# A change to a kernel

A Trainium2 kernel in Tile for eight cores. Each change is traced through the code before it is run; then its result is given, and at the end why.

## The inputs

From the reference program:

~~~python
D_MODEL = 2048
BATCH = 1
SEQ = 256
DEPTH = 1
CHUNK = 64
Q_BLOCK = 128
N_BRANCH = 3
D_RNN = D_MODEL // 2
N_RNN_BLOCKS = 8
RNN_BLOCK = D_RNN // N_RNN_BLOCKS
CONV_WIDTH = 4
LRU_C = 8.0
N_HEADS = 8
HEAD_DIM = 128
D_ATTN = N_HEADS * HEAD_DIM
D_POOL = D_MODEL // 2
POOL_WINDOWS = (2, 4, 8, 16)
N_POOL_GROUPS = 4
POOL_GROUP = D_POOL // N_POOL_GROUPS
D_FF = ((-(-8 * D_MODEL // 3) + 255) // 256) * 256
NORM_EPS = 1e-6
IN_SIZES = (D_RNN, D_RNN, D_ATTN, D_ATTN, D_ATTN, N_HEADS, D_POOL, N_BRANCH * D_MODEL)
D_IN = D_RNN * 2 + D_ATTN * 3 + N_HEADS + D_POOL + N_BRANCH * D_MODEL
kernel_name = "hybrid_rglru_fox_pool_block"
_drawn_inputs = setup_float32
def setup_float32(seed: int = 0) -> dict:
    key = jax.random.key(0)
    ks = jax.random.split(key, 24)
    f32 = jnp.float32
    nrm = lambda k, shape, s: jax.random.normal(k, shape, f32) * s
    a8 = jax.random.uniform(ks[10], (DEPTH, D_RNN), f32, 0.9, 0.999)
    a = a8 ** (1.0 / LRU_C)
    lru_lambda = jnp.log(a) - jnp.log1p(-a)
    return {
        "x": jax.random.normal(ks[0], (BATCH, SEQ, D_MODEL), f32),
        "g_mix": 1.0 + nrm(ks[1], (DEPTH, D_MODEL), 0.05),
        "w_in": nrm(ks[2], (DEPTH, D_MODEL, D_IN), D_MODEL ** -0.5),
        "b_forget": jax.random.uniform(ks[3], (DEPTH, N_HEADS), f32, 1.0, 4.0),
        "conv_w": nrm(ks[4], (DEPTH, CONV_WIDTH, D_RNN), CONV_WIDTH ** -0.5),
        "conv_b": nrm(ks[5], (DEPTH, D_RNN), 0.02),
        "w_rg": nrm(ks[6], (DEPTH, N_RNN_BLOCKS, RNN_BLOCK, RNN_BLOCK), RNN_BLOCK ** -0.5),
        "b_rg": nrm(ks[7], (DEPTH, D_RNN), 0.02),
        "w_ig": nrm(ks[8], (DEPTH, N_RNN_BLOCKS, RNN_BLOCK, RNN_BLOCK), RNN_BLOCK ** -0.5),
        "b_ig": nrm(ks[9], (DEPTH, D_RNN), 0.02),
        "lru_lambda": lru_lambda,
        "w_pool": nrm(ks[11], (DEPTH, N_POOL_GROUPS, POOL_GROUP, POOL_GROUP), POOL_GROUP ** -0.5),
        "pool_scale": 1.0 + nrm(ks[12], (DEPTH, D_POOL), 0.1),
        "w_branch_rnn": nrm(ks[13], (DEPTH, D_RNN, D_MODEL), D_RNN ** -0.5),
        "w_branch_attn": nrm(ks[14], (DEPTH, D_ATTN, D_MODEL), D_ATTN ** -0.5),
        "w_branch_pool": nrm(ks[15], (DEPTH, D_POOL, D_MODEL), D_POOL ** -0.5),
        "w_out": nrm(ks[16], (DEPTH, D_MODEL, D_MODEL), D_MODEL ** -0.5),
        "g_ffn": 1.0 + nrm(ks[17], (DEPTH, D_MODEL), 0.05),
        "w_ffn_in": nrm(ks[18], (DEPTH, D_MODEL, 2 * D_FF), D_MODEL ** -0.5),
        "w_ffn_out": nrm(ks[19], (DEPTH, D_FF, D_MODEL), D_FF ** -0.5),
        "g_final": 1.0 + nrm(ks[20], (D_MODEL,), 0.05),
    }
def setup_float32(seed=0):
    import zlib
    import numpy as np
    out = dict(_drawn_inputs(seed))
    spreads = {}
    factors = {'b_rg': 63.911, 'b_ig': 40.289}
    for name, (base, spread) in spreads.items():
        noise = np.random.default_rng([zlib.crc32(name.encode()), seed]).standard_normal(out[name].shape)
        drawn = base * np.exp(spread * noise) if base else spread * noise
        out[name] = __import__('jax').numpy.asarray(drawn.astype(out[name].dtype))
    for name, factor in factors.items():
        out[name] = (out[name] * factor).astype(out[name].dtype)
    return out
def setup_inputs():
    return {k: jnp.asarray(v).astype(jnp.bfloat16) for k, v in setup_float32(0).items()}
~~~

## The kernel

This version passes the check below. Parts that the changes do not touch are left out, as marked.

~~~python
import concourse.bass as bass
from concourse import mybir
from concourse.replica_groups import get_cc_xor_peer_info
BF = mybir.dt.bfloat16
F32 = mybir.dt.float32
ALU = mybir.AluOpType
AF = mybir.ActivationFunctionType
AX = mybir.AxisListType
ENG = mybir.EngineType
CORES = ("core_a", "core_b", "hbm")
D, S, FF = 2048, 256, 5632
FPC = FF // 8
KB = D // 128
EPS = 1e-6
OFF_RX, OFF_RY, OFF_Q, OFF_K, OFF_V, OFF_F, OFF_P, OFF_G = 0, 1024, 2048, 3072, 4096, 5120, 5128, 6152
R_CW, R_CB, R_BR, R_BI, R_LAM, R_PS, R_GF, R_GO = 0, 4, 5, 6, 7, 8, 9, 11
NROW = 13
def input_shard_spec():
    return {
        "b_forget": (None, CORES),
        "conv_w": (None, None, CORES),
        "conv_b": (None, CORES),
# ... lines 23 to 37 left out
def kernel(tc, ins, outs):
# ... lines 39 to 44 left out
    with ExitStack() as es:
        sb = es.enter_context(tc.sbuf_pool(name="sb", bufs=1))
        wk = es.enter_context(tc.sbuf_pool(name="wk", bufs=2))
        ps = es.enter_context(tc.psum_pool(name="ps", bufs=5))
        pq = es.enter_context(tc.psum_pool(name="pq", bufs=3))
        def PS(shape, name, dt=F32):
            return ps.tile(shape, dt, name=name, tag="mm")
        def PQ(shape, name, dt=F32):
            return pq.tile(shape, dt, name=name, tag="sm")
        def st(shape, dt, name, tag=None):
            return sb.tile(shape, dt, name=name, tag=tag or name)
        es.enter_context(tc.manual_schedule(engines={ENG.PE, ENG.DVE, ENG.Activation, ENG.Pool, ENG.SP}))
        V, A, G, T = nc.vector, nc.scalar, nc.gpsimd, nc.tensor
        G4 = [(0, 64), (64, 64), (128, 64), (192, 64)]
        GO = [(0, 128), (128, 80), (208, 48)]
        ysrc = [st([128, S], BF, f"ysrc{b}") for b in range(3)]
        xb = st([128, 10240], BF, "xb")
        yall = [xb[:, b * 2048:(b + 1) * 2048].rearrange("p (r t) -> p r t", r=8) for b in range(3)]
        msrc = [st([128, 2, n], BF, f"msrc{i}") for i, (t0, n) in enumerate(G4)]
        mall = [xb[:, 6144 + i * 1024:7168 + i * 1024].rearrange("p (r j t) -> p r j t", r=8, j=2) for i in range(4)]
        xsrc = [st([128, n + 1], F32, f"xsrc{i}") for i, (t0, n) in enumerate(G4)]
        xallb = st([128, 4, 8, 65], F32, "xallb")
        xall = [xallb[:, i] for i in range(4)]
        acts = [st([128, 2, 256], BF, "act0")]
        act1 = st([128, 2, 2, 128], BF, "act1")
        acts += [act1[:, 0], act1[:, 1]]
        act2 = st([128, 2, 128], BF, "act2")
        acts += [act2[:, 0:1], act2[:, 1:2]]
        actt = st([64, S], BF, "actt")
        tall = st([128, 8, S], BF, "tall")
        aall = [v.rearrange("p (r j t) -> p r j t", r=8, j=j)
                for j, v in ((2, xb[:, 0:4096]), (2, xb[:, 4096:6144]), (2, xb[:, 6144:8192]),
                             (1, xb[:, 8192:9216]), (1, xb[:, 9216:10240]))]
        fsrc = [st([n, 129], F32, f"fsrc{i}") for i, (t0, n) in enumerate(GO)]
        fall = [st([n, 8, 129], F32, f"fall{i}") for i, (t0, n) in enumerate(GO)]
        x1 = st([128, 2, S], BF, "x1")
        bR = st([128, 2, 4 + S], BF, "bR")
# ... lines 82 to 85 left out
        V.memset(bR[:, :, 0:4], 0.0)
        shared = [bR, bQ, bV, bF, xb, tall] + [xallb] + fall
        onesq = st([128, 128], BF, "onesq")
        G.memset(onesq[:], 1.0)
        onesb = onesq[:, 0:1]
        identb = st([128, 128], BF, "identb")
        G.affine_select(out=identb[:], in_=onesq[:], pattern=[[-1, 128]], compare_op=ALU.is_equal,
                        fill=0.0, base=0, channel_multiplier=1)
        NSEM = 6 + 3 + 4 + 4 + 4 + 3
        cc = es.enter_context(tc.collective(replica_groups=[list(range(8))], shared_outs=[t[:] for t in shared], sems=NSEM))
        semi = iter(range(NSEM))
        def gather(dst, src, pat="R p f -> S p R f", after=None):
            s = cc.sems[next(semi)]
            if after is not None:
                hold(G.memset(pen[:], 0.0), after)
            cc.remote_dma_broadcast_einops(dst, src, remote_sem=s, repeat=pat)
            cc.wait_inc(s, 16, acquire=[dst])
        def a2a(dst, src, pat="R p S f -> S p R f"):
            s = cc.sems[next(semi)]
            cc.remote_dma_broadcast_einops(dst, src, remote_sem=s, rearrange=pat)
            cc.wait_inc(s, 16, acquire=[dst])
        pen = st([128, 1], F32, "pen")
        def hold(i, after):
            tc.add_manual_dep(i.ins, after.ins.name,
                              mybir.DependencyInfo(mybir.DependencyClass.Sync, mybir.DependencyReason.DATA), reason="pace")
        xt = st([128, 2, D], BF, "xt")
        big = []
        def load(t, src, pace=True, depth=4):
            i = nc.sync.dma_start(out=t, in_=src)
            if not pace:
                return
            if len(big) >= 6:
                hold(i, big[-depth])
            big.append(i)
# ... lines 120 to 122 left out
        A.dma_start(out=gmv[0:16, :], in_=ins["g_mix"][0].rearrange("(k p) -> k p", p=128))
        HD = D // 2
# ... lines 125 to 136 left out
        def w_block(name, off, t=None, depth=4):
            if t is None:
                t = st([128, KB, 256], BF, name)
            for k in range(0, KB, 4):
                load(t[:, k:k + 4, :], w_in[:, k:k + 4, bass.ds(off, 256)], depth=depth)
            return t
        w_R = w_block("w_R", par_sp * (OFF_RY - OFF_RX) + pair * 256 + OFF_RX)
        w_g = st([128, 3, KB, 256], BF, "w_g", "a2")
        w_gs = [w_g[:, b] for b in range(3)]
        w_block(None, pid_sp * 256 + OFF_G, w_gs[0], 5)
        wrg = st([128, 128], BF, "wrg")
        wig = st([128, 128], BF, "wig")
        load(wrg[:], ins["w_rg"][0, 0], False)
        load(wig[:], ins["w_ig"][0, 0], False)
        load(bFs[:], w_in[:, bass.ds(pid_sp * 2, 2), OFF_F:OFF_F + 8], False)
        w_Q = w_block("w_Q", par_sp * (OFF_K - OFF_Q) + pair * 256 + OFF_Q)
        w_V = st([128, KB, 260], BF, "w_V")
# ... lines 154 to 156 left out
        w_pl = st([128, 2, 128], BF, "w_pl")
        load(w_pl[:], ins["w_pool"][0, 0].rearrange("(k p) c -> p k c", p=128), False)
        w_block(None, pid_sp * 256 + OFF_G + 2 * D, w_gs[2])
        wb = []
# ... lines 161 to 168 left out
            load(wo[:, k:k + 4, :], wov[:, k:k + 4, :], depth=3 if k < 12 else 4)
        xo = st([128, 2, 256], BF, "xo")
        w_fi = ins["w_ffn_in"][0].rearrange("(k p) (g c) -> p k g c", p=128, g=2)
        def load_fi(t, a, n, kn, k0=0, k1=KB):
            for k in range(k0, k1, kn):
                for gu in range(2):
                    load(t[:, k:k + kn, gu, :], w_fi[:, k:k + kn, gu, bass.ds(pid_sp * FPC + a, n)], depth=(4, 2, 2 + gu, 4)[k // 4] if a == 0 else 4 if k < 6 else 6 if k < 10 else 8)
        wtab = st([128, 8], F32, "wtab")
        for g, w in enumerate((2.0, 4.0, 8.0, 16.0)):
            G.memset(wtab[:, 2 * g:2 * g + 2], w)
        tp1 = st([128, 16], F32, "tp1")
        G.iota(tp1[:], pattern=[[1, 16]], base=1, channel_multiplier=0, allow_small_or_imprecise_dtypes=True)
        sp1 = st([128, 1], F32, "sp1")
        G.iota(sp1[:], pattern=[[1, 1]], base=1, channel_multiplier=1, allow_small_or_imprecise_dtypes=True)
        tmt = st([128, 256], F32, "tmt")
        G.iota(tmt[:], pattern=[[1, 256]], base=0, channel_multiplier=-1, allow_small_or_imprecise_dtypes=True)
        ones = st([128, 128], F32, "ones")
        G.memset(ones[:], 1.0)
        ident = st([128, 128], F32, "ident")
        G.affine_select(out=ident[:], in_=ones[:], pattern=[[-1, 128]], compare_op=ALU.is_equal,
                        fill=0.0, base=0, channel_multiplier=1)
        neghalf = st([128, 2], F32, "neghalf")
        G.memset(neghalf[:], -0.5)
        for r, n in ((R_BR, "b_rg"), (R_BI, "b_ig"), (R_PS, "pool_scale")):
            G.dma_start(out=vec[r:r + 1, :], in_=ins[n][:])
        G.dma_start(out=vec[R_GF:R_GF + 2, :], in_=ins["g_ffn"][0].rearrange("(k p) -> k p", p=128))
        G.dma_start(out=vec[R_GO:R_GO + 2, :], in_=ins["g_final"][:].rearrange("(k p) -> k p", p=128))
        G.dma_start(out=vec[R_LAM:R_LAM + 1, :], in_=ins["lru_lambda"][:])
        G.dma_start(out=vec[R_CW:R_CW + 4, :], in_=ins["conv_w"][0])
        G.dma_start(out=vec[R_CB:R_CB + 1, :], in_=ins["conv_b"][:])
        bfg = st([128, 1], BF, "bfg")
        G.dma_start(out=bfg[:], in_=ins["b_forget"][0].partition_broadcast(128))
        zer = st([128, 512], BF, "zer", "hh0")
        V.memset(zer[:], 0.0)
        ss = st([128, 4], F32, "ss")
        junk = st([128, D], BF, "junk")
        hT = st([128, KB, S], BF, "hT")
        warm = PQ([128, 128], "warm")
        def warmup(n):
            for _ in range(n):
                T.matmul(warm[:], onesq[:], onesq[:], start=True, stop=True)
        wsel = st([128, 1], F32, "wsel")
        V.tensor_copy(wsel[:], wtab[:, bass.ds(pid_dve, 1)])
        nwsel = st([128, 1], F32, "nwsel")
        V.tensor_scalar(out=nwsel[:], in0=wsel[:], scalar1=-1.0, scalar2=None, op0=ALU.mult)
        iw = st([128, 1], F32, "iw")
        V.reciprocal(iw[:], wsel[:])
        icnt = st([128, 256], F32, "icnt")
        V.tensor_scalar(out=icnt[:, 0:16], in0=tp1[:], scalar1=wsel[:], scalar2=None, op0=ALU.min)
        V.reciprocal(icnt[:, 0:16], icnt[:, 0:16])
        nc0 = st([128, 1], F32, "nc0")
        V.tensor_scalar(out=nc0[:], in0=sp1[:], scalar1=wsel[:], scalar2=-1.0, op0=ALU.min, op1=ALU.mult)
        V.tensor_scalar(out=icnt[:, 16:256], in0=tmt[:, 16:256], scalar1=0.0, scalar2=iw[:], op0=ALU.mult, op1=ALU.add)
        band = st([128, 256], F32, "band")
        V.tensor_scalar(out=band[:], in0=tmt[:], scalar1=0.0, scalar2=None, op0=ALU.is_ge)
        warmup(21)
        gmx = st([128, 16], F32, "gmx")
        def ssq(h, a):
            A.activation(junk[:, a * HD:(a + 1) * HD], xt[:, h, a * HD:(a + 1) * HD], AF.Square,
                         accum_out=ss[:, 2 * a + h:2 * a + h + 1])
# ... lines 229 to 232 left out
        for h, o in ((0, 0), (0, 1), (0, 2), (0, 3), (1, 0), (1, 1), (1, 2), (1, 3)):
            pt = pts[h, o] = (PQ if (h, o) == (1, 3) else PS)([128, 4, 128], "pt", BF)
            for kk in range(4):
                k = o * 4 + kk
                T.transpose(pt[:, kk, :], xt[:, h, k * 128:(k + 1) * 128], identb[:])
            if (h, o) == (0, 0):
                vp = PQ([128, 16], "vp")
                T.matmul(vp[:], gmv[:], identb[:, 0:16], start=True, stop=True)
                V.tensor_copy(gmx[:], vp[:])
        def hT_evac(h, o):
            dst = hT[:, o * 4:o * 4 + 4, h * 128:(h + 1) * 128]
            if (h, o) != (1, 3):
                V.tensor_tensor(out=dst, in0=pts[h, o][:], in1=gmx[:, o * 4:o * 4 + 4].unsqueeze(2).to_broadcast([128, 4, 128]), op=ALU.mult)
            else:
                for kk in range(4):
                    A.activation(dst[:, kk], pts[h, o][:, kk, :], AF.Copy, scale=gmx[:, 12 + kk:13 + kk])
        for h, o in ((0, 0), (0, 1), (1, 0), (1, 1), (0, 2), (1, 2)):
            hT_evac(h, o)
        rs1 = st([128, 2], F32, "rs1")
        V.tensor_tensor(out=rs1[:], in0=ss[:, 0:2], in1=ss[:, 2:4], op=ALU.add)
        V.tensor_scalar(out=rs1[:], in0=rs1[:], scalar1=1.0 / D, scalar2=EPS, op0=ALU.mult, op1=ALU.add)
        G.tensor_tensor(out=rs1[:], in0=rs1[:], in1=neghalf[:], op=ALU.pow)
        hT_evac(0, 3)
        hT_evac(1, 3)
        wA = st([128, KB, 2, 256], BF, "wA", "xt")
        load_fi(wA, 0, 256, 4, 0, 12)
        def split(dst, src):
            V.tensor_copy(dst[:, 0], src)
            V.tensor_tensor(out=dst[:, 1], in0=src, in1=dst[:, 0], op=ALU.subtract)
        def bcol(t):
            return t.to_broadcast([128, 128])
        rsh = st([128, 2, 2], BF, "rsh")
        split(rsh, rs1[:])
        V.tensor_copy(xo[:], xt[:, :, bass.ds(pid_dve * 256, 256)])
        V.scalar_tensor_tensor(out=band[:], in0=tmt[:], scalar=wsel[:], in1=band[:], op0=ALU.is_lt, op1=ALU.mult)
        B0 = st([128, 256], BF, "B0")
        V.tensor_copy(B0[:, 128:256], band[:, 128:256])
        V.scalar_tensor_tensor(out=B0[:, 0:128], in0=ident[:], scalar=nc0[:], in1=band[:, 0:128],
                               op0=ALU.mult, op1=ALU.add)
        bf32 = st([128, 1], F32, "bf32")
        V.tensor_copy(bf32[:], bfg[:])
        def proj(w, a, name):
            p = PS([128, S], name)
            for k in range(KB):
                T.matmul(p[:], w[:, k, a:a + 128], hT[:, k, :], start=(k == 0), stop=(k == KB - 1))
            return p
        def tokmajor(w, width, p, h):
            for k in range(KB):
                T.matmul(p, hT[:, k, h * 128:(h + 1) * 128], w[:, k, 0:width], start=(k == 0), stop=(k == KB - 1))
        gt = st([128, 2, 3, S], BF, "gt")
        def gate(b, j):
            p_g = proj(w_gs[b], j * 128, "p_g")
            z = wk.tile([128, S], F32, name="z")
            V.tensor_tensor(out=z[:], in0=p_g[:], in1=rbc[:], op=ALU.mult)
            return z
        def gate_act(b, j, z):
            A.activation(gt[:, j, b, :], z[:], AF.Tanh, scale=0.5)
        def swap(dst, src):
            sem = cc.sems[next(semi)]
            for arm in tc.SwitchCoreId([ENG.Pool]):
                peer = get_cc_xor_peer_info(arm.logical, 1, node_id_4=arm.node_id_4)
                cc.remote_dma(dst, src, remote_sem=sem, pid=peer.peer_pid, routing_id=peer.peer_routing_id,
                              dma_engine_mask=peer.peer_dma_mask)
                cc.wait_inc(sem, peer.peer_dma_mask.bit_count(), acquire=[dst])
        p_R = PQ([128, 2, S], "p_R")
        T.matmul(p_R[:].rearrange("p j t -> p (j t)"), identb[:], zer[:], start=True, stop=False)
        KO = list(range(KB))
        for k in KO:
            for j in range(2):
                T.matmul(p_R[:, j, :], w_R[:, k, j * 128:(j + 1) * 128], hT[:, k, :], start=False, stop=(k == KO[-1] and j == 1))
        p_g00 = PS([128, S], "p_g")
        for k in range(6):
            T.matmul(p_g00[:], w_gs[0][:, k, 0:128], hT[:, k, :], start=(k == 0), stop=False)
        p_b = PQ([128, S], "p_b")
        for h in range(2):
            for i in range(2):
                T.matmul(p_b[:, h * 128:(h + 1) * 128], bcol(rsh[:, i, h:h + 1]), identb[:], start=(i == 0), stop=(i == 1))
        for k in range(6, KB):
            T.matmul(p_g00[:], w_gs[0][:, k, 0:128], hT[:, k, :], start=False, stop=(k == KB - 1))
        rbc = st([128, S], F32, "rbc")
        V.tensor_copy(rbc[:], p_b[:])
        rb1 = rbc[:].unsqueeze(1)
        sR = st([128, 1, S], BF, "sR")
        V.tensor_tensor(out=sR[:], in0=p_R[:, bass.ds(1 - par, 1), :], in1=rb1, op=ALU.mult)
        swap(bR[:, 1, 4:4 + S], sR[:, 0, :])
        V.tensor_tensor(out=bR[:, 0:1, 4:4 + S], in0=p_R[:, bass.ds(par, 1), :], in1=rb1, op=ALU.mult)
        vp2 = PQ([128, NROW], "vp2")
        T.matmul(vp2[:], vec[:], identb[:, 0:NROW], start=True, stop=True)
        cst = st([128, NROW], F32, "cst")
        V.tensor_copy(cst[:], vp2[:])
        B1 = st([128, 128], BF, "B1")
        V.scalar_tensor_tensor(out=B1[:], in0=ident[:], scalar=nwsel[:], in1=band[:, 0:128],
                               op0=ALU.mult, op1=ALU.add)
        def cc1(i):
            return cst[:, i:i + 1]
        tiny = st([128, 12], F32, "tiny")
        def tn(i):
            return tiny[:, i:i + 1]
        A.activation(tn(0), cc1(R_LAM), AF.Abs)
        A.activation(tn(1), tn(0), AF.Exp, scale=-1.0)
        gather(bF[:], bFs[:].rearrange("p k c -> p (k c)"))
        V.tensor_scalar(out=tn(2), in0=tn(1), scalar1=1.0, scalar2=None, op0=ALU.add)
        A.activation(tn(3), tn(2), AF.Ln)
        A.preload_act_table_set("exp_and_others")
        z00 = wk.tile([128, S], F32, name="z")
        V.tensor_tensor(out=z00[:], in0=p_g00[:], in1=rbc[:], op=ALU.mult)
        gate_act(0, 0, z00)
        V.tensor_scalar(out=tn(4), in0=tn(2), scalar1=-1.0, scalar2=None, op0=ALU.add)
        V.tensor_scalar(out=tn(6), in0=cc1(R_LAM), scalar1=0.0, scalar2=None, op0=ALU.min)
        V.tensor_scalar(out=tn(5), in0=tn(4), scalar1=0.0, scalar2=None, op0=ALU.is_equal)
        V.tensor_scalar(out=tn(9), in0=cc1(R_BR), scalar1=0.5, scalar2=None, op0=ALU.mult)
        V.tensor_tensor(out=tn(4), in0=tn(4), in1=tn(5), op=ALU.add)
        V.tensor_scalar(out=tn(10), in0=cc1(R_BI), scalar1=0.5, scalar2=None, op0=ALU.mult)
        V.reciprocal(tn(4), tn(4))
        ls4, lsm4, hbr, hbi = tn(7), tn(8), tn(9), tn(10)
        u = st([128, S], F32, "u")
        u1 = u[:].unsqueeze(1)
        def conv(k):
            if k == 0:
                V.tensor_scalar(out=u1, in0=bR[:, bass.ds(par, 1), 1:1 + S], scalar1=cc1(R_CW), scalar2=cc1(R_CB), op0=ALU.mult, op1=ALU.add)
            else:
                V.scalar_tensor_tensor(out=u1, in0=bR[:, bass.ds(par, 1), 1 + k:1 + k + S], scalar=cc1(R_CW + k), in1=u1,
                                       op0=ALU.mult, op1=ALU.add)
        conv(0)
        V.scalar_tensor_tensor(out=tn(3), in0=tn(3), scalar=tn(4), in1=tn(5), op0=ALU.mult, op1=ALU.add)
        conv(1)
        V.tensor_tensor(out=tn(3), in0=tn(3), in1=tn(1), op=ALU.mult)
        conv(2)
        V.tensor_tensor(out=tn(6), in0=tn(6), in1=tn(3), op=ALU.subtract)
        conv(3)
        V.tensor_scalar(out=tn(7), in0=tn(6), scalar1=4.0, scalar2=None, op0=ALU.mult)
        V.tensor_scalar(out=tn(8), in0=tn(6), scalar1=-4.0, scalar2=None, op0=ALU.mult)
# ... lines 365 to 369 left out
        g1 = st([128, S], F32, "g1")
        gg = g1[:].unsqueeze(1)
        V.tensor_tensor(out=gg, in0=ry, in1=ry, op=ALU.mult)
        V.tensor_scalar(out=gg, in0=gg, scalar1=0.044715, scalar2=1.0, op0=ALU.mult, op1=ALU.add)
        V.tensor_tensor(out=gg, in0=gg, in1=ry, op=ALU.mult)
        tri = st([128, 128], BF, "tri")
        G.affine_select(out=tri[:], in_=onesq[:], pattern=[[1, 128]], compare_op=ALU.is_ge,
                        fill=0.0, base=0, channel_multiplier=-1)
        maskn = st([128, 128], BF, "maskn")
        G.memset(maskn[:], 0.0)
        G.affine_select(out=maskn[:], in_=maskn[:], pattern=[[-1, 128]], compare_op=ALU.is_ge,
                        fill=-1e30, base=0, channel_multiplier=1)
        gate_act(0, 1, z01)
        p_Q = PS([128, 2, S], "p_Q")
        for j in range(2):
            for k in range(KB):
                T.matmul(p_Q[:, j, :], w_Q[:, k, j * 128:(j + 1) * 128], hT[:, k, :], start=(k == 0), stop=(k == KB - 1))
                if j == 1 and k == 6:
                    p_ri = PQ([128, 2, S], "p_ri")
                    T.matmul(p_ri[:, 0, :], wrg[:], ub[:], start=True, stop=True)
                    T.matmul(p_ri[:, 1, :], wig[:], ub[:], start=True, stop=True)
        tr = st([128, S], F32, "tr")
        ti = st([128, S], F32, "ti")
# ... lines 393 to 400 left out
        iu = st([128, S], F32, "iu")
        V.scalar_tensor_tensor(out=iu[:], in0=ti[:], scalar=1.0, in1=u[:], op0=ALU.add, op1=ALU.mult)
        V.scalar_tensor_tensor(out=gg, in0=gg, scalar=1.0, in1=ry, op0=ALU.add, op1=ALU.mult)
        sQ = st([128, 1, S], BF, "sQ")
        QS = 128.0 ** -0.25
        V.scalar_tensor_tensor(out=sQ[:], in0=p_Q[:, bass.ds(1 - par, 1), :], scalar=QS, in1=rb1, op0=ALU.mult, op1=ALU.mult)
        swap(bQ[:, 1, :], sQ[:, 0, :])
        V.scalar_tensor_tensor(out=bQ[:, 0:1, :], in0=p_Q[:, bass.ds(par, 1), :], scalar=QS, in1=rb1, op0=ALU.mult, op1=ALU.mult)
        a2 = st([128, S], F32, "a2t")
        V.tensor_tensor(out=a2[:], in0=aa[:], in1=aa[:], op=ALU.mult)
        V.scalar_tensor_tensor(out=a2[:], in0=a2[:], scalar=1.0, in1=th[:], op0=ALU.add, op1=ALU.mult)
        V.tensor_scalar(out=a2[:], in0=a2[:], scalar1=2.0 ** -60, scalar2=None, op0=ALU.max)
        A.activation(a2[:], a2[:], AF.Ln)
        A.activation(a2[:], a2[:], AF.Exp, scale=0.5)
        V.tensor_tensor(out=iu[:], in0=iu[:], in1=a2[:], op=ALU.mult)
        fl = st([128, 2], F32, "fl")
        for h in range(2):
            p_v = PS([128, 257], "p_v")
            tokmajor(w_V, 257, p_v[:], h)
            A.activation(bV[:, 0, h, :], p_v[:, 0:256], AF.Copy, scale=rs1[:, h:h + 1])
            V.tensor_scalar(out=fl[:, h:h + 1], in0=p_v[:, 256:257], scalar1=rs1[:, h:h + 1], scalar2=bf32[:],
                            op0=ALU.mult, op1=ALU.add)
        swap(bV[:, 1], bV[:, 0])
        fa = st([128, 2], F32, "fa")
# ... lines 425 to 428 left out
        V.tensor_scalar(out=fm[:], in0=fl[:], scalar1=-1.0, scalar2=0.0, op0=ALU.mult, op1=ALU.max)
# ... lines 430 to 433 left out
        V.tensor_tensor(out=fl[:], in0=fm[:], in1=fa[:], op=ALU.add)
# ... lines 435 to 438 left out
        V.scalar_tensor_tensor(out=ysrc[0][:], in0=g1[:], scalar=0.125, in1=hh[:], op0=ALU.mult, op1=ALU.mult)
# ... lines 440 to 445 left out
        def g11(k0, k1):
            for k in range(k0, k1):
                T.matmul(p_g[:], w_gs[1][:, k, 128:256], hT[:, k, :], start=(k == 0), stop=(k == KB - 1))
        g11(0, 4)
        for h in range(2):
            nk = h + 1
            sc = PQ([128, nk, 128], f"sc{h}")
            for kb in range(nk):
                T.matmul(sc[:, kb, :], qT[:, 0, h * 128:(h + 1) * 128], kT[:, 0, kb * 128:(kb + 1) * 128], start=True, stop=False)
                for j in range(kb + 1):
                    for i in range(2):
                        T.matmul(sc[:, kb, :], bcol(flh[:, i, j:j + 1]), (tri if j == kb else onesq)[:], start=False,
                                 stop=(kb != h and j == kb and i == 1))
                if kb == h:
                    T.matmul(sc[:, kb, :], identb[:], maskn[:], start=False, stop=True)
            if h == 1:
                vt = st([128, 1, 2, 128], BF, "vt")
                ut = st([128, 1, 2, 256], BF, "ut")
                V.tensor_copy(ut[:], bV[:, bass.ds(1 - par, 1), :, :])
                V.tensor_copy(vt[:], bV[:, bass.ds(par, 1), :, bass.ds(par * 128, 128)])
            V.tensor_reduce(out=mx[:, h:h + 1], in_=sc[:], axis=AX.XY, op=ALU.max, negate=True)
            A.activation(prob[:, h:h + nk, :], sc[:], AF.Exp, bias=mx[:, h:h + 1], accum_out=rs[:, h:h + 1])
        A.preload_act_table_set("silu_and_others")
        def normalize(h):
            pr = prob[:, h:2 * h + 1, :]
            V.reciprocal(rs[:, h:h + 1], rs[:, h:h + 1])
            V.tensor_scalar(out=pr, in0=pr, scalar1=rs[:, h:h + 1], scalar2=None, op0=ALU.mult)
        normalize(0)
        z10 = wk.tile([128, S], F32, name="z")
        V.tensor_tensor(out=z10[:], in0=p_g10[:], in1=rbc[:], op=ALU.mult)
        normalize(1)
        gate_act(1, 0, z10)
        g11(4, 11)
        p_g20 = PS([128, S], "p_g")
        def g20(k0, k1):
            for k in range(k0, k1):
                T.matmul(p_g20[:], w_gs[2][:, k, 0:128], hT[:, k, :], start=(k == 0), stop=(k == KB - 1))
        pws = []
        for c in range(2):
            pw = PQ([128, S], "pw")
            T.matmul(pw[:], ut[:, 0, 0, c * 128:(c + 1) * 128], B0[:], start=True, stop=False)
            T.matmul(pw[:, 128:256], ut[:, 0, 1, c * 128:(c + 1) * 128], B1[:], start=False, stop=True)
            pws.append(pw)
        ptp = PQ([128, 3, 128], "ptp", BF)
        for i in range(3):
            T.transpose(ptp[:, i, :], prob[:, i, :], identb[:])
            if i == 0:
                g11(11, 15)
# ... lines 494 to 498 left out
        for c in range(2):
            V.tensor_tensor(out=pooled[:, c, :], in0=pws[c][:], in1=icnt[:], op=ALU.mult)
        p_o = PQ([128, S], "p_o")
        T.matmul(p_o[:, 0:128], vt[:, 0, 0, :], pT[:, 0, :], start=True, stop=True)
        T.matmul(p_o[:, 128:256], vt[:, 0, 0, :], pT[:, 1, :], start=True, stop=False)
        T.matmul(p_o[:, 128:256], vt[:, 0, 1, :], pT[:, 2, :], start=False, stop=True)
        V.tensor_scalar(out=ysrc[1][:], in0=p_o[:], scalar1=0.5, scalar2=None, op0=ALU.mult)
        gather(yall[1], ysrc[1][:])
        for i, (t0, n) in enumerate(G4):
            G.memset(xsrc[i][:, n:n + 1], 0.0)
        g20(4, 8)
        p_yc = PQ([128, S], "p_yc")
        for c in range(2):
            T.matmul(p_yc[:], w_pl[:, c, :], pooled[:, c, :], start=(c == 0), stop=(c == 1))
        V.tensor_scalar(out=ysrc[2][:], in0=p_yc[:], scalar1=cc1(R_PS), scalar2=0.5, op0=ALU.mult, op1=ALU.mult)
        gather(yall[2], ysrc[2][:])
        g20(8, KB)
        z0 = wk.tile([128, S], F32, name="z")
        V.tensor_tensor(out=z0[:], in0=p_g[:], in1=rbc[:], op=ALU.mult)
        gate_act(1, 1, z0)
        z20 = wk.tile([128, S], F32, name="z")
        V.tensor_tensor(out=z20[:], in0=p_g20[:], in1=rbc[:], op=ALU.mult)
# ... lines 521 to 523 left out
        for i, (t0, n) in enumerate(G4):
            pb = PS([128, 2, 3, n], "pb")
            for b in range(3):
                for j in range(2):
# ... lines 528 to 530 left out
            m3 = wk.tile([128, 2, 3, n], F32, name="m3")
            V.scalar_tensor_tensor(out=m3[:].rearrange("p j b t -> p (j b) t"),
                                   in0=gt[:, :, :, t0:t0 + n].rearrange("p j b t -> p (j b) t"), scalar=1.0,
                                   in1=pb[:].rearrange("p j b t -> p (j b) t"), op0=ALU.add, op1=ALU.mult)
            V.tensor_tensor(out=m3[:, :, 0, :], in0=m3[:, :, 0, :], in1=m3[:, :, 1, :], op=ALU.add)
            V.tensor_tensor(out=msrc[i][:], in0=m3[:, :, 0, :], in1=m3[:, :, 2, :], op=ALU.add)
            gather(mall[i], msrc[i][:], "R p j f -> S p R j f")
        sqs = [st([128, 3, 64], BF, f"sq{i}") for i in range(2)]
        for t in sqs:
            V.memset(t[:], 0.0)
        def send_x1(i):
            t0, n = G4[i]
            p_s = PQ([128, 1], "p_s")
            for j in range(2):
                T.matmul(p_s[:], sqs[i % 2][:, j:j + 2, :].rearrange("p j t -> p (j t)"), onesb, start=(j == 0), stop=(j == 1))
            V.tensor_copy(xsrc[i][0:n, n:n + 1], p_s[0:n, :])
            gather(xall[i], xsrc[i][:])
        def late_weights(after):
            n = len(big)
            load_fi(wA, 0, 256, 4, 12, KB)
            hold(big[n], after)
        for i, (t0, n) in enumerate(G4):
            px = PS([128, 2, n], "px")
            h, o = t0 // 128, t0 % 128
            for j in range(2):
                T.matmul(px[:, j, :], xo[:, h, j * 128:(j + 1) * 128], identb[:, o:o + n], start=True, stop=False)
                for k in range(KB):
                    T.matmul(px[:, j, :], wo[:, k, j * 128:(j + 1) * 128], mall[i][:, k // 2, k % 2, :],
                             start=False, stop=(k == KB - 1))
                    if i > 0 and j == 1 and k == 5:
                        send_x1(i - 1)
            A.activation(sqs[i % 2][:, 0:2, :], px[:], AF.Square)
            for j in range(2):
# ... lines 564 to 566 left out
            if i == 1:
                late_weights(v)
        wB = st([128, KB, 2, 448], BF, "wB", "a2")
        load_fi(wB, 256, 448, 2)
        nB = len(big)
        wfv = ins["w_ffn_out"][0].rearrange("(r q) c -> q r c", r=8)
        wfo = []
        for c2, tg in enumerate(("w_R", "w_Q")):
            t = st([128, 8, 2, 256], BF, f"wfo{c2}", tg)
            for c in range(2):
                r0 = (2 * c2 + c) * 128
                hs = 4 + 4 * c2
                for h in range(0, 8, hs):
                    load(t[:, h:h + hs, c, :], wfv[r0:r0 + 128, h:h + hs, :], depth=6)
            wfo.append(t)
        wf2 = st([128, 12, 256], BF, "wf2", "w_V")
        for e in range(2):
            load(wf2[e * 64:(e + 1) * 64, 8:12, :], wfv[640:704, e::2, :], depth=6)
        for h in range(0, 8, 4):
            load(wf2[:, h:h + 4, :], wfv[512:640, h:h + 4, :], depth=6)
        rbc2 = st([128, S], F32, "rbc2", "u")
        r2s = {}
        def rstd2(i):
            t0, m = G4[i]
            r2 = wk.tile([128, 1], F32, name="r2")
            V.tensor_reduce(out=r2[:], in_=xall[i][:, :, m:m + 1], axis=AX.XY, op=ALU.add)
            V.tensor_scalar(out=r2[:], in0=r2[:], scalar1=1.0 / D, scalar2=EPS, op0=ALU.mult, op1=ALU.add)
            G.tensor_tensor(out=r2[:], in0=r2[:], in1=neghalf[:, 0:1], op=ALU.pow)
            r2s[i] = r2
        dgs = {}
        def diag2(i):
            m = G4[i][1]
            dgs[i] = wk.tile([128, 2, 1], BF, name="dg")
            split(dgs[i], r2s[i][:])
        def rbcast(i):
            t0, m = G4[i]
            p_r = PQ([128, m], "p_r")
            for e in range(2):
                T.matmul(p_r[:], bcol(dgs[i][:, e, :]), identb[:, 0:m], start=(e == 0), stop=(e == 1))
            V.tensor_copy(rbc2[:, t0:t0 + m], p_r[:])
        def xk(k, g0, g1):
            return xallb[:, g0:g1, k // 2, (k % 2) * 32:(k % 2 + 1) * 32].bitcast(BF)
        def ffn_mm(p, w, k, g0, g1):
            T.matmul(p.rearrange("p (g t) -> p g t", t=64), w, xk(k, g0, g1), start=(k == 0), stop=(k == KB - 1))
        def finish(pg, pu, j, g0, g1):
            n, t0 = (g1 - g0) * 64, g0 * 64
            zt = wk.tile([128, 2, n], F32, name=f"zt{n}", tag="zt")
            V.tensor_tensor(out=zt[:, 0, :], in0=pg, in1=rbc2[:, t0:t0 + n], op=ALU.mult)
            V.tensor_tensor(out=zt[:, 1, :], in0=pu, in1=rbc2[:, t0:t0 + n], op=ALU.mult)
            sg = wk.tile([128, n], F32, name=f"sg{n}", tag="sg")
            A.activation(sg[:], zt[:, 0, :], AF.Silu)
            if j in (2, 3):
                V.tensor_tensor(out=act1[:, :, j - 2, :], in0=sg[:].rearrange("p (h t) -> p h t", h=2),
                                in1=zt[:, 1, :].rearrange("p (h t) -> p h t", h=2), op=ALU.mult)
                return
            dst = acts[0][:, j, t0:t0 + n] if j < 2 else act2[:, t0 // 128, :]
            V.tensor_tensor(out=dst, in0=sg[:], in1=zt[:, 1, :], op=ALU.mult)
        def chunk(w, jj, g0, g1):
            pf = PS([128, 2, (g1 - g0) * 64], "pf")
            for gu in range(2):
                for k in range(KB):
                    ffn_mm(pf[:, gu, :], w[:, k, gu, jj * 128:(jj + 1) * 128], k, g0, g1)
            return pf[:, 0, :], pf[:, 1, :]
        def ffn_k(i, k0, k1):
            for k in range(k0, k1):
                for j in range(2):
                    for gu in range(2):
                        T.matmul(pfs[i, j][gu], wA[:, k, gu, j * 128:(j + 1) * 128], xk(k, i, i + 1).rearrange("p g t -> p (g t)"),
                                 start=False, stop=(k == KB - 1 and gu == 1))
        def ffn_a(i):
            if i > 0:
                diag2(i - 1)
            rstd2(i)
            pf = [PS([128, 2, 64], "pf") for j in range(2)]
            for j in range(2):
                T.matmul(pf[j][:].rearrange("p g t -> p (g t)"), identb[:], zer[:, 0:128], start=True, stop=False)
            for j in range(2):
                pfs[i, j] = pf[j][:, 0, :], pf[j][:, 1, :]
            ffn_k(i, 0, 6)
            if i == 0:
                send_x1(3)
            ffn_k(i, 6, 8)
        def ffn_fin(i):
            for j in range(2):
                finish(*pfs[i, j], j, i, i + 1)
        def tail():
            pf = PS([128, S], "pf")
            for k in range(KB):
                ffn_mm(pf[:], wt[:, k].rearrange("p g c -> p (g c)"), k, 0, 4)
            zt = wk.tile([128, S], F32, name="ztt", tag="z")
            V.tensor_tensor(out=zt[:], in0=pf[:], in1=rbc2[:], op=ALU.mult)
            sg = wk.tile([128, S], F32, name="sgt", tag="sg")
            zu = wk.tile([64, S], F32, name="zu", tag="zt")
            A.activation(sg[0:64, :], zt[0:64, :], AF.Silu)
            A.copy(zu[:], zt[64:128, :])
            V.tensor_tensor(out=actt[:], in0=sg[0:64, :], in1=zu[:], op=ALU.mult)
        def send_act(i):
            gather(aall[i], acts[i] if i > 0 else acts[i][:], "R p j f -> S p R j f", big[nB - 3] if i == 0 else big[-2] if i == 3 else None)
        pfs = {}
        ffn_a(0)
        ffn_a(1)
        diag2(1)
        ffn_k(0, 8, 12)
        ffn_k(1, 8, 12)
        rbcast(0)
        rbcast(1)
        ffn_k(0, 12, KB)
        ffn_k(1, 12, KB)
        rstd2(2)
        ffn_fin(0)
        diag2(2)
        rstd2(3)
        ffn_fin(1)
        diag2(3)
        for i in range(2, 4):
            for j in range(2):
                pfs[i, j] = chunk(wA, j, i, i + 1)
            rbcast(i)
            ffn_fin(i)
        send_act(0)
        p23 = [PS([128, S], "pg2"), PS([128, S], "pu2"), PS([128, S], "pg3"), PQ([128, S], "pu3")]
        for k in range(KB):
            for jj in range(2):
                for gu in range(2):
                    ffn_mm(p23[2 * jj + gu][:], wB[:, k, gu, jj * 128:(jj + 1) * 128], k, 0, 4)
        wt = st([128, KB, 2, 64], BF, "wt", "w_branch_pool")
        V.tensor_copy(wt[:], wB[:, :, :, 384:448])
        finish(p23[0][:], p23[1][:], 2, 0, 4)
        finish(p23[2][:], p23[3][:], 3, 0, 4)
        send_act(1)
        tail()
        gather(tall[0:64], actt[:])
        for h in range(2):
            finish(*chunk(wB, 2, 2 * h, 2 * h + 2), 4, 2 * h, 2 * h + 2)
            send_act(3 + h)
            if h == 0:
                send_act(2)
        A.preload_act_table_set("natural_log_exp_and_others")
        epsv = st([128, 1], F32, "epsv")
        G.memset(epsv[:], EPS)
        pot = [PS([128, 2, n], "po") for t0, n in GO[:2]] + [PS([128, GO[2][1]], "po") for j in range(2)]
        po = [[pot[0][:, 0, :], pot[0][:, 1, :]], [pot[1][:, 0, :], pot[1][:, 1, :]], [pot[2][:], pot[3][:]]]
        def out_mm(gi, j, w, src, stop=False):
            T.matmul(po[gi][j], w[:, j * 128:(j + 1) * 128], src, start=False, stop=stop)
        def out_pairs(c2, gis, js=(0, 1), rs=range(8)):
            for gi in gis:
                t0, n = GO[gi]
                for j in js:
                    for r in rs:
                        for c in range(2):
                            src = aall[0][:, r, c, t0:t0 + n] if c2 == 0 else aall[1 + t0 // 128][:, r, c, t0 % 128:t0 % 128 + n]
                            out_mm(gi, j, wfo[c2][:, r, c, :], src)
        def out_last(gi, js=(0, 1)):
            t0, n = GO[gi]
            hf, o = t0 // 128, t0 % 128
            for j in js:
                for r in range(8):
                    out_mm(gi, j, wf2[:, r, :], aall[3 + hf][:, r, 0, o:o + n])
                for p in range(4):
                    out_mm(gi, j, wf2[:, 8 + p, :], tall[:, 2 * p, t0:t0 + n], p == 3 and (j == 1 or gi == 2))
        def join():
            V.tensor_copy(tall[64:128, 0::2, :], tall[0:64, 1::2, :])
        def evac_out(gi, js=(0, 1)):
            n = GO[gi][1]
            for j in js:
                V.tensor_scalar(out=ygs[gi][:, j, :], in0=po[gi][j], scalar1=cc1(R_GO + j), scalar2=None, op0=ALU.mult)
            for j in js:
                A.activation(y2s[gi][:, j, :], po[gi][j], AF.Square)
        def turn_out(gi, js=(0, 1)):
            n = GO[gi][1]
            pz = PQ([n, len(js), 128], "pz", BF)
            for j in js:
                T.transpose(pz[:, j - js[0], :], ygs[gi][:, j, :], identb[:])
            V.tensor_copy(fsrc[gi][:, js[0] * 64:(js[-1] + 1) * 64].bitcast(BF), pz[:].rearrange("p a f -> p (a f)"))
        def send_out(gi):
            p_n = p_ns[gi] = PQ([GO[gi][1], 1], "p_n")
            for j in range(2):
                T.matmul(p_n[:], y2s[gi][:, j, :], onesb, start=(j == 0), stop=(j == 1))
            A.copy(fsrc[gi][:, 128:129], p_ns[gi][:])
            gather(fall[gi][:], fsrc[gi][:])
        ygs = [st([128, 2, n], BF, f"yg{gi}") for gi, (t0, n) in enumerate(GO)]
        y2s = [st([128, 2, n], BF, f"y2{gi}") for gi, (t0, n) in enumerate(GO)]
        p_ns = {}
        r3s = {}
        def sum_out(gi):
            t0, n = GO[gi]
            r3 = r3s[gi] = st([128, 1], F32, f"r3{gi}")
            V.tensor_reduce(out=r3[0:n, :], in_=fall[gi][:, :, 128:129], axis=AX.XY, op=ALU.add)
        def rstd_out(gi):
            t0, n = GO[gi]
            r3 = r3s[gi]
            A.activation(r3[0:n, :], r3[0:n, :], AF.Ln, scale=1.0 / D, bias=epsv[0:n, :])
            A.activation(r3[0:n, :], r3[0:n, :], AF.Exp, scale=-0.5)
        fos = [st([n, 8, 256], BF, f"fo{gi}", ("junk", "w_branch_rnn", "w_branch_attn")[gi]) for gi, (t0, n) in enumerate(GO)]
        def scale_dve(gi, r0, r1):
            V.tensor_scalar(out=fos[gi][:, r0:r1, :], in0=fall[gi][:, r0:r1, 0:128].bitcast(BF),
                            scalar1=r3s[gi][0:GO[gi][1], :], scalar2=None, op0=ALU.mult)
        def scale_act(gi, r0):
            A.activation(fos[gi][:, r0:8, :], fall[gi][:, r0:8, 0:128].bitcast(BF), AF.Copy, scale=r3s[gi][0:GO[gi][1], :])
        def store_out(gi, r0, r1, q=nc.sync):
            t0, n = GO[gi]
            q.dma_start(out=out[0, t0:t0 + n, r0 * 256:r1 * 256], in_=fos[gi][:, r0:r1, :].rearrange("p r f -> p (r f)"))
        for gi, (t0, n) in enumerate(GO):
            if gi < 2:
                T.matmul(pot[gi][:], identb[:], x1[:, :, t0:t0 + n], start=True, stop=False)
            else:
                for j in range(2):
                    T.matmul(po[gi][j], identb[:], x1[:, j, t0:t0 + n], start=True, stop=False)
        out_pairs(0, (0, 1, 2))
        out_pairs(1, (0,))
# ... lines 777 to 816 left out
~~~

## The check

Each version is built for the chip and then run in the instruction-level simulator with its race detector on. The run must end, and the outputs must be finite and agree with the reference within bounds. A version can fail by a data race, a semaphore race, a deadlock, NaN or inf, wrong values, a read of memory that it has not written, or a refusal by the build. The simulator fills memory that was never written with NaN and refuses most reads of bytes that still belong to an earlier tile. Tile gives a tile its slot at its first write; tiles of one tag take their slots in the order in which the code first writes them, while other ready work may be reordered; a deadlock over slots is found when the kernel is built.

## Change 1, to the kernel above

~~~diff
--- before.py
+++ after.py
@@ -187,7 +187,7 @@
         ident = st([128, 128], F32, "ident")
         G.affine_select(out=ident[:], in_=ones[:], pattern=[[-1, 128]], compare_op=ALU.is_equal,
                         fill=0.0, base=0, channel_multiplier=1)
-        neghalf = st([128, 2], F32, "neghalf")
+        neghalf = st([128, 4], F32, "neghalf")
         G.memset(neghalf[:], -0.5)
         for r, n in ((R_BR, "b_rg"), (R_BI, "b_ig"), (R_PS, "pool_scale")):
             G.dma_start(out=vec[r:r + 1, :], in_=ins[n][:])
@@ -198,8 +198,6 @@
         G.dma_start(out=vec[R_CB:R_CB + 1, :], in_=ins["conv_b"][:])
         bfg = st([128, 1], BF, "bfg")
         G.dma_start(out=bfg[:], in_=ins["b_forget"][0].partition_broadcast(128))
-        zer = st([128, 512], BF, "zer", "hh0")
-        V.memset(zer[:], 0.0)
         ss = st([128, 4], F32, "ss")
         junk = st([128, D], BF, "junk")
         hT = st([128, KB, S], BF, "hT")
@@ -251,7 +249,7 @@
         rs1 = st([128, 2], F32, "rs1")
         V.tensor_tensor(out=rs1[:], in0=ss[:, 0:2], in1=ss[:, 2:4], op=ALU.add)
         V.tensor_scalar(out=rs1[:], in0=rs1[:], scalar1=1.0 / D, scalar2=EPS, op0=ALU.mult, op1=ALU.add)
-        G.tensor_tensor(out=rs1[:], in0=rs1[:], in1=neghalf[:], op=ALU.pow)
+        G.tensor_tensor(out=rs1[:], in0=rs1[:], in1=neghalf[:, 0:2], op=ALU.pow)
         hT_evac(0, 3)
         hT_evac(1, 3)
         wA = st([128, KB, 2, 256], BF, "wA", "xt")
@@ -295,11 +293,10 @@
                               dma_engine_mask=peer.peer_dma_mask)
                 cc.wait_inc(sem, peer.peer_dma_mask.bit_count(), acquire=[dst])
         p_R = PQ([128, 2, S], "p_R")
-        T.matmul(p_R[:].rearrange("p j t -> p (j t)"), identb[:], zer[:], start=True, stop=False)
         KO = list(range(KB))
         for k in KO:
             for j in range(2):
-                T.matmul(p_R[:, j, :], w_R[:, k, j * 128:(j + 1) * 128], hT[:, k, :], start=False, stop=(k == KO[-1] and j == 1))
+                T.matmul(p_R[:, j, :], w_R[:, k, j * 128:(j + 1) * 128], hT[:, k, :], start=(k == KO[0] and j == 0), stop=(k == KO[-1] and j == 1))
         p_g00 = PS([128, S], "p_g")
         for k in range(6):
             T.matmul(p_g00[:], w_gs[0][:, k, 0:128], hT[:, k, :], start=(k == 0), stop=False)
@@ -585,25 +582,19 @@
         for h in range(0, 8, 4):
             load(wf2[:, h:h + 4, :], wfv[512:640, h:h + 4, :], depth=6)
         rbc2 = st([128, S], F32, "rbc2", "u")
-        r2s = {}
-        def rstd2(i):
-            t0, m = G4[i]
-            r2 = wk.tile([128, 1], F32, name="r2")
-            V.tensor_reduce(out=r2[:], in_=xall[i][:, :, m:m + 1], axis=AX.XY, op=ALU.add)
+        r2 = st([128, 4], F32, "r2")
+        r2h = st([128, 2, 4], BF, "r2h")
+        def rstd2():
+            V.tensor_reduce(out=r2[:], in_=xallb[:, :, :, 64:65].rearrange("p g r o -> p g (r o)"), axis=AX.X, op=ALU.add)
             V.tensor_scalar(out=r2[:], in0=r2[:], scalar1=1.0 / D, scalar2=EPS, op0=ALU.mult, op1=ALU.add)
-            G.tensor_tensor(out=r2[:], in0=r2[:], in1=neghalf[:, 0:1], op=ALU.pow)
-            r2s[i] = r2
-        dgs = {}
-        def diag2(i):
-            m = G4[i][1]
-            dgs[i] = wk.tile([128, 2, 1], BF, name="dg")
-            split(dgs[i], r2s[i][:])
-        def rbcast(i):
-            t0, m = G4[i]
-            p_r = PQ([128, m], "p_r")
-            for e in range(2):
-                T.matmul(p_r[:], bcol(dgs[i][:, e, :]), identb[:, 0:m], start=(e == 0), stop=(e == 1))
-            V.tensor_copy(rbc2[:, t0:t0 + m], p_r[:])
+            G.tensor_tensor(out=r2[:], in0=r2[:], in1=neghalf[:], op=ALU.pow)
+            split(r2h, r2[:])
+        def rbcast():
+            p_r = PQ([128, S], "p_r")
+            for i, (t0, m) in enumerate(G4):
+                for e in range(2):
+                    T.matmul(p_r[:, t0:t0 + m], bcol(r2h[:, e, i:i + 1]), identb[:, 0:m], start=(e == 0), stop=(e == 1))
+            V.tensor_copy(rbc2[:], p_r[:])
         def xk(k, g0, g1):
             return xallb[:, g0:g1, k // 2, (k % 2) * 32:(k % 2 + 1) * 32].bitcast(BF)
         def ffn_mm(p, w, k, g0, g1):
@@ -627,28 +618,22 @@
                 for k in range(KB):
                     ffn_mm(pf[:, gu, :], w[:, k, gu, jj * 128:(jj + 1) * 128], k, g0, g1)
             return pf[:, 0, :], pf[:, 1, :]
+        pfs = [PS([128, 4, 64], "pf") for i in range(4)]
         def ffn_k(i, k0, k1):
             for k in range(k0, k1):
                 for j in range(2):
                     for gu in range(2):
-                        T.matmul(pfs[i, j][gu], wA[:, k, gu, j * 128:(j + 1) * 128], xk(k, i, i + 1).rearrange("p g t -> p (g t)"),
-                                 start=False, stop=(k == KB - 1 and gu == 1))
-        def ffn_a(i):
-            if i > 0:
-                diag2(i - 1)
-            rstd2(i)
-            pf = [PS([128, 2, 64], "pf") for j in range(2)]
-            for j in range(2):
-                T.matmul(pf[j][:].rearrange("p g t -> p (g t)"), identb[:], zer[:, 0:128], start=True, stop=False)
-            for j in range(2):
-                pfs[i, j] = pf[j][:, 0, :], pf[j][:, 1, :]
-            ffn_k(i, 0, 6)
-            if i == 0:
-                send_x1(3)
-            ffn_k(i, 6, 8)
+                        T.matmul(pfs[i][:, 2 * j + gu, :], wA[:, k, gu, j * 128:(j + 1) * 128],
+                                 xk(k, i, i + 1).rearrange("p g t -> p (g t)"),
+                                 start=(k == 0 and j == 0 and gu == 0), stop=(k == KB - 1 and j == 1 and gu == 1))
         def ffn_fin(i):
-            for j in range(2):
-                finish(*pfs[i, j], j, i, i + 1)
+            t0 = i * 64
+            zt = wk.tile([128, 2, 2, 64], F32, name="zt4", tag="zt")
+            V.tensor_tensor(out=zt[:].rearrange("p j g t -> p (j g) t"), in0=pfs[i][:],
+                            in1=rbc2[:, t0:t0 + 64].unsqueeze(1).to_broadcast([128, 4, 64]), op=ALU.mult)
+            sg = wk.tile([128, 2, 64], F32, name="sg4", tag="sg")
+            A.activation(sg[:], zt[:, :, 0, :], AF.Silu)
+            V.tensor_tensor(out=acts[0][:, :, t0:t0 + 64], in0=sg[:], in1=zt[:, :, 1, :], op=ALU.mult)
         def tail():
             pf = PS([128, S], "pf")
             for k in range(KB):
@@ -662,26 +647,16 @@
             V.tensor_tensor(out=actt[:], in0=sg[0:64, :], in1=zu[:], op=ALU.mult)
         def send_act(i):
             gather(aall[i], acts[i] if i > 0 else acts[i][:], "R p j f -> S p R j f", big[nB - 3] if i == 0 else big[-2] if i == 3 else None)
-        pfs = {}
-        ffn_a(0)
-        ffn_a(1)
-        diag2(1)
-        ffn_k(0, 8, 12)
-        ffn_k(1, 8, 12)
-        rbcast(0)
-        rbcast(1)
-        ffn_k(0, 12, KB)
-        ffn_k(1, 12, KB)
-        rstd2(2)
-        ffn_fin(0)
-        diag2(2)
-        rstd2(3)
-        ffn_fin(1)
-        diag2(3)
-        for i in range(2, 4):
-            for j in range(2):
-                pfs[i, j] = chunk(wA, j, i, i + 1)
-            rbcast(i)
+        for i in range(4):
+            ffn_k(i, 0, 6)
+            if i == 0:
+                send_x1(3)
+                rstd2()
+            ffn_k(i, 6, 8)
+        for i in range(4):
+            ffn_k(i, 8, KB)
+            if i == 0:
+                rbcast()
             ffn_fin(i)
         send_act(0)
         p23 = [PS([128, S], "pg2"), PS([128, S], "pu2"), PS([128, S], "pg3"), PQ([128, S], "pu3")]
~~~

### Trace

1. Hunks in order.
 - `neghalf` becomes [128,4].
 - `zer` (tag "hh0") and its memset are deleted.
 - The `rs1` pow reads `neghalf[:, 0:2]`.
 - `p_R` loses the `zer` matmul, and k=0, j=0 takes start.
 - `rstd2`, `diag2` and `rbcast` become one `rstd2()` on `r2` [128,4] and `r2h` [128,2,4] in `sb`, and one `rbcast()` into a PQ tile [128,256].
 - `pfs` becomes four PS tiles [128,4,64] written by `ffn_k`; `ffn_a` goes; `ffn_fin` works on whole tiles.
 - The driver loops are rewritten; `send_x1(3)` stays after `ffn_k(0, 0, 6)`.

2. `neghalf`. `G.memset(neghalf[:], -0.5)` fills all four columns. The first pow takes [128,2] against `rs1` [128,2], the second [128,4] against `r2` [128,4]. All operands are fp32 in SBUF, which GPSIMD can reach. Shapes agree.

3. `zer`. Its printed readers were the `p_R` opener and the opener in `ffn_a`, both removed. `hh` is created in omitted lines (435 to 438); no printed tile other than `zer` has tag "hh0". Whether an omitted line reads `zer` cannot be seen; no printed line does.

4. `p_R` without the zeroing. The tile is [128,2,256] fp32, 2048 bytes, exactly one bank. Suspicion: does the j=1 matmul at k=0, with start=False, add to stale bytes?
 - k=0, j=0, start=True, M=128: the Trainium skill's PSUM page says such a matmul clears the written bits of the whole 2 KiB bank over the quadrants it writes, here all four. It then overwrites columns 0–255 and sets their bits.
 - k=0, j=1, start=False: columns 256–511 have clear bits, so it overwrites and sets them.
 - k=7: both halves accumulate. k=15, j=1 carries stop.
 No second start occurs in this bank during the group. PE matmuls run in program order, so the clear comes before the j=1 write. `p_g00` and `p_b` are interleaved later in other tiles, each in its own bank. The simulator follows the written bits, so the result is the plain sum. Stale data is never added.

5. `pfs[i]`, [128,4,64] fp32 = 1024 bytes in one padded bank. Start is only at k=0, j=0, gu=0, index 0. Indices 1, 2 and 3 at k=0 find clear bits and overwrite. At k=1 and after, all four accumulate. At k=15, index 3 stops the group.
 The calls for one i are `ffn_k(i,0,6)`, `ffn_k(i,6,8)` and `ffn_k(i,8,16)`, so every k occurs once, in order. Other i use other banks, so no start in between clears these bits. The skill's idiom for groups sharing a bank asks for disjoint columns with start on the first matmul only; columns 0–63, 64–127, 128–191 and 192–255 are disjoint.

6. Slots of tag "mm", five. The four `px` tiles come first. `pfs[0]` to `pfs[3]` take slots at their first matmuls, in code order 0, 1, 2, 3, not at the list comprehension. Can four live tiles block? `px[3]` may still hold the fifth slot, giving 4 + 1 = 5. Earlier `px` tiles are freed by ACT and DVE readers already in those queues. `p23` starts after all `ffn_k` on PE: one slot is free or comes from `px[3]`, and others follow as `ffn_fin(0)` and `ffn_fin(1)` read `pfs`. Those need only `rbcast`, which stands earlier on PE. No cycle.

7. `rstd2()`. The input `xallb[:, :, :, 64:65]` is [128,4,8,1]; merging `(r o)` joins an 8-count dim of step 65 with a unit dim. The builder already joins a unit dim with mismatched step in `xk(k, i, i + 1).rearrange("p g t -> p (g t)")`, though there the unit dim leads. Axis X sums the 8 ranks and leaves [128,4], as the old per-group XY sum did.
 Are all four statistics present? `gather(xall[i], xsrc[i][:])` for i = 0, 1, 2 comes in the `px` loop, and `send_x1(3)` is called immediately before `rstd2()`. Its `wait_inc` acquires `xall[3]`, so the reduce depends on all four. Rows 64–127 of each statistic hold the gathered `G.memset(xsrc[i][:, n:n + 1], 0.0)`, so the pow there gives 1000, finite.

8. Could the cross-core wait hang? `send_x1(3)` needs PE `p_s`, a DVE copy, then the Pool send. On DVE that copy precedes the reduce; on Pool the send and its wait precede the pow. PE reaches `p_s` after `ffn_k(0,0,6)`, which needs only `xall[0]` and `wA`. Every core sends group 3 before any instruction needing group 3. PE later waits in `ffn_k(3,0,6)`, behind its own `p_s`. `wA` k=12–15 comes from `late_weights`, issued earlier and held only after `v` at i=1. Progress holds.

9. `split(r2h, r2[:])` writes `r2h[:, 0]` and `r2h[:, 1]`, both [128,4], as hi and lo parts. In `rbcast()`, lhsT is `r2h[:, e, i:i+1]` broadcast to [128,128] and rhs is `identb[:, 0:64]`, so out[m,n] = r2[n,i]; rows 64–127 contribute 1000·0.
 Four groups share a bank, each with its own start. Does i=1's start destroy i=0? It clears bits, not data, and i=0's group finished with e=1 before. For i=3, columns 192–255 overwrite at e=0 and accumulate at e=1. The single copy then reads 256 written columns, and `rbc2[:]` is filled before any `ffn_fin`.

10. `ffn_fin(i)`. `pfs[i][:]` [128,4,64] is the only PSUM input; in1 is SBUF, broadcast with step 0 over four. Index 2*j+gu matches `(j g)` of `zt`. Silu takes gu=0 into `sg` [128,2,64]; the product with gu=1 goes to `acts[0][:, :, t0:t0+64]`. For i=0 tokens 0–63, for i=3 tokens 192–255: all of act0 is written before `send_act(0)`. `zt4` takes 1024 bytes where the tag's other tiles take 2048, so `wk` does not grow; what `r2` and `r2h` add to `sb` is a few dozen bytes.

11. Semaphores and reuse of `xb`. The number of `gather` and `swap` calls is unchanged, so `NSEM` still fits. `aall[0]` lands on the old `yall[0]` and `yall[1]`. A sender reaches `send_act(0)` only after act0 includes group 3, hence after `xall[3]` arrived from all cores, each of which had by then finished its `px` matmuls on `mall[3]`. The order against remote writes survives.

12. PSUM collisions. DVE reads `pfs[0]` while PE writes `pfs[1]`, a different bank. Tile waits order each read of `pfs[i]` after its k=15 matmul and each slot's reuse after its reads.

13. Weighing. The riskiest new access is the start=False first write to unwritten columns of `pfs[i]` and `p_R`; it is closed by `start=(k == 0 and j == 0 and gu == 0)`, respectively the start at `KO[0]`, j=0, which clears the bank first. The remaining doubts are the unit-dim merge in `rstd2` and a possible unseen use of `zer`. The forecast is a pass.

Verdict before the run: it passes the check (chance of passing: 84 in 100).

### Result

The version passed the check.

## Why change 1 passed

A near version read memory that it had not written, or went out of bounds:

~~~text
concourse.bass_interp.WorkerFailure: Worker process crashed during simulation: 2 (exit code 1), 3 (exit code 1), 4 (exit code 1), 5 (exit code 1), 6 (exit code 1), 8 (exit code 1)
Worker 2 raised RuntimeError: Attempt to read data for sbuf tensor xallb_124 (id: 18) accessed memory that's partially uninitialized
(The other workers' errors are in this exception's `raised`, and on stderr.)
~~~

From that version to this one:

~~~diff
--- before.py
+++ after.py
@@ -648,9 +648,9 @@
         def send_act(i):
             gather(aall[i], acts[i] if i > 0 else acts[i][:], "R p j f -> S p R j f", big[nB - 3] if i == 0 else big[-2] if i == 3 else None)
-        rstd2()
         for i in range(4):
             ffn_k(i, 0, 6)
             if i == 0:
                 send_x1(3)
+                rstd2()
             ffn_k(i, 6, 8)
         for i in range(4):
~~~

The merged `rstd2()` is the fragile place. Its `tensor_reduce` over `xallb[:, :, :, 64:65]` reads the statistics column of all four groups at once, while group 3's column exists only after `send_x1(3)` runs `gather(xall[i], xsrc[i][:])`. Groups 0 to 2 were already sent in the `px` loop.

The deciding rule is a settled fact of the tools: `cc.wait_inc(s, 16, acquire=[dst])` executes nothing by itself. Of the reads and writes of `dst` on this core, it makes only the later ones wait for the count. A reduce emitted earlier has no wait and no data.

Here `send_x1(3)` stands directly before `rstd2()`, so the reduce comes after the declaration for `xall[3]` and waits.

The near version called `rstd2()` before the loop containing `send_x1(3)`. Only the place of that call differs between the two versions, so the read of `xallb_124` that the message calls "partially uninitialized" is that reduce: three groups announced, the fourth not yet announced or fully written.

In the kernel before the change, per-group `rstd2(i)` protected this read: `ffn_a(0)` read only `xall[0]` and then called `send_x1(3)`, and `rstd2(3)` came long after.

The dropped `zer` openers hold by the PSUM skill page: one start clears the bank's written bits, and the other columns' first matmuls overwrite.

On a chip. No chip run of this version is shown, and a pass in the simulator leaves that open.

The trace in hindsight. Step 7 decided it, with the call order and `acquire`.

Step 8 is false in "the send and its wait precede the pow" on Pool: by default `wait_inc` holds no engine; the DVE reduce waits. Also in step 8, "held only after `v`" is false: `load` also paces with `hold(i, big[-depth])`, and `late_weights` adds the hold on `v` to the first of its two loads only.

Step 10's "the tag's other tiles take 2048" is false: `zu` takes 1024, and `finish` with n=128 takes 1024; 2048 is the maximum.

Step 13 ranked the PSUM first writes as riskiest; the near run shows the ordering of step 7 was the place that breaks.

The pass settles the unit-dim merge and an unseen use of `zer`. Step 3's place for `hh` rested on left-out lines.

To carry over. When per-group reads of a gathered buffer are merged into one read of all groups, check that the code declares the last group's gather, with its `acquire`, before that read.
